# A change to a kernel

A Trainium2 kernel in Tile for eight cores. Each change is traced through the code before it is run; then its result is given, and at the end why.

## The inputs

From the reference program:

~~~python
D_MODEL = 1024
BATCH = 1
SEQ = 256
DEPTH = 1
GRID_W = 64
SSM_HEADS = 16
SSM_HEAD_DIM = 64
SSM_INNER = SSM_HEADS * SSM_HEAD_DIM
SSM_GROUPS = 2
SSM_STATE = 128
SSM_CONV = 5
SSM_CHUNK = 128
CONV_CH = SSM_INNER + 2 * SSM_GROUPS * SSM_STATE
ATTN_HEADS = 8
ATTN_KV_HEADS = 2
ATTN_HEAD_DIM = 128
ATTN_Q_WIDTH = ATTN_HEADS * ATTN_HEAD_DIM
ATTN_KV_WIDTH = ATTN_KV_HEADS * ATTN_HEAD_DIM
ATTN_Q_BLOCK = 128
ROPE_THETA = 10000.0
ROPE_AXIS_DIM = ATTN_HEAD_DIM // 2
N_BRANCHES = 2
Z_END = SSM_INNER
XBC_END = Z_END + CONV_CH
DTF_END = XBC_END + SSM_HEADS
DTB_END = DTF_END + SSM_HEADS
Q_END = DTB_END + ATTN_Q_WIDTH
K_END = Q_END + ATTN_KV_WIDTH
V_END = K_END + ATTN_KV_WIDTH
IN_COLS = V_END + N_BRANCHES * D_MODEL
SPLITS = [Z_END, XBC_END, DTF_END, DTB_END, Q_END, K_END, V_END]
N_EXPERTS = 32
TOP_K = 4
D_EXPERT = D_MODEL
SWIGLU_LIMIT = 7.0
SWIGLU_ALPHA = 1.702
MOE_BLOCK = 128
NORM_EPS = 1e-6
kernel_name = "hybrid_ssd_axial_gqa_moe_encoder"
~~~

The reference program's inputs, by name, type and shape, before any split over the cores:

~~~text
x: bfloat16 [1, 256, 1024]
g_mix: bfloat16 [1, 1024]
w_in: bfloat16 [1, 1024, 6176]
conv_w: bfloat16 [1, 5, 1536]
conv_b: bfloat16 [1, 1536]
dt_bias_f: bfloat16 [1, 16]
dt_bias_b: bfloat16 [1, 16]
a_log_f: bfloat16 [1, 16]
a_log_b: bfloat16 [1, 16]
d_skip: bfloat16 [1, 16]
g_ssm: bfloat16 [1, 1024]
q_norm_g: bfloat16 [1, 128]
k_norm_g: bfloat16 [1, 128]
w_br_ssm: bfloat16 [1, 1024, 1024]
w_br_attn: bfloat16 [1, 1024, 1024]
w_out: bfloat16 [1, 1024, 1024]
g_ffn: bfloat16 [1, 1024]
w_router: bfloat16 [1, 1024, 32]
b_router: bfloat16 [1, 32]
w_mlp1: bfloat16 [1, 32, 1024, 2048]
b_mlp1: bfloat16 [1, 32, 2048]
w_mlp2: bfloat16 [1, 32, 1024, 1024]
b_mlp2: bfloat16 [1, 32, 1024]
g_final: bfloat16 [1024]
~~~

## The kernel

This version passes the check below.

~~~python
import ml_dtypes
import numpy as np
import concourse.bass as bass
from concourse import mybir
BF = mybir.dt.bfloat16
H = mybir.dt.float16
F = mybir.dt.float32
U32 = mybir.dt.uint32
OP = mybir.AluOpType
AF = mybir.ActivationFunctionType
AX = mybir.AxisListType
CORES = ("core_a", "core_b", "hbm")
GROUPS = [list(range(8))]
EPS = 1e-6
CAP = 64
DEPTH = 3
RING_A = 26
RING_B = 6
GATES = (10, 13, 16)
def input_shard_spec():
    return {
        "w_mlp1": (None, CORES, None, None),
        "w_mlp2": (None, CORES, None, None),
        "b_mlp1": (None, CORES, None),
        "b_mlp2": (None, CORES, None),
        "dt_bias_f": (None, CORES),
        "dt_bias_b": (None, CORES),
        "a_log_f": (None, CORES),
        "a_log_b": (None, CORES),
        "d_skip": (None, CORES),
        "g_ssm": (None, CORES),
        "w_br_ssm": (None, None, CORES),
        "w_br_attn": (None, None, CORES),
        "w_out": (None, None, CORES),
    }
def const_tables():
    p = np.arange(128)
    ident = np.eye(128, dtype=np.float32)
    tri = (p[:, None] < p[None, :]).astype(np.float32)
    iota = np.broadcast_to(p.astype(np.float32)[None, :], (128, 128))
    t = np.arange(256)
    inv = (10000.0 ** (-np.arange(0, 64, 2, dtype=np.float32) / np.float32(64))).astype(np.float32)
    ar = (t // 64).astype(np.float32)[:, None] * inv
    ac = (t % 64).astype(np.float32)[:, None] * inv
    ang = np.stack([ar, ac], 1)
    cos = np.cos(ang).reshape(2, 128, 64).transpose(1, 0, 2).reshape(128, 128)
    sin = np.sin(ang).reshape(2, 128, 64).transpose(1, 0, 2).reshape(128, 128)
    sg = np.zeros((128, 2), np.float32)
    sg[0:2, 0] = 1.0
    sg[2:4, 0] = -1.0
    sg[2:4, 1] = 1.0
    blk = (p[:, None] // 4 == p[None, :] // 4).astype(np.float32)
    tabb = np.concatenate([ident, tri, blk, iota[:, 0:CAP]], 1).astype(ml_dtypes.bfloat16)
    tabf = np.concatenate([cos, sin, sg], 1).astype(np.float32)
    sel = np.zeros((4, 512), np.float32)
    for r in range(4):
        sel[r, r * 128:(r + 1) * 128] = 1.0
    selb = np.zeros((8, 640), np.float32)
    for q in range(8):
        selb[q, q * CAP:(q + 1) * CAP] = 1.0
    for i in range(128):
        selb[i % 4, 512 + i] = 1.0
    core = np.zeros((8, 8), np.float32)
    for r in range(8):
        core[r, 0:4] = 4 * r + np.arange(4)
        core[r, 4] = 1.0 if r == 0 else 0.0
    return tabb, tabf, sel, selb.astype(ml_dtypes.bfloat16), core
def kernel(tc, ins, outs):
    nc = tc.nc
    tabb_np, tabf_np, sel_np, selb_np, core_np = const_tables()
    tabb_d = nc.inline_tensor(tabb_np, name="ctabb")
    tabf_d = nc.inline_tensor(tabf_np, name="ctabf")
    sel_d = nc.inline_tensor(sel_np, name="cseltab")
    selb_d = nc.inline_tensor(selb_np, name="cselbtab")
    core_d = nc.inline_tensor(core_np, name="ccoretab")
    V, S, P, T = nc.vector, nc.scalar, nc.gpsimd, nc.tensor
    DD = mybir.DependencyInfo(mybir.DependencyClass.Sync, mybir.DependencyReason.DATA)
    with (
        tc.sbuf_pool(name="kp", bufs=1) as kp,
        tc.sbuf_pool(name="wt", bufs=1) as wt,
        tc.psum_pool(name="ps", bufs=8) as ps,
    ):
        def bank(shape, dt=F):
            return ps.tile(shape, dt, tag="b", name="b")
        def kt(name, shape, dt=F):
            return kp.tile(shape, dt, name=name)
        hist = []
        gate_on = []
        def load(out, in_):
            i = nc.sync.dma_start(out=out, in_=in_)
            if gate_on:
                tc.add_manual_dep(i.ins, gate_on.pop().ins.name, DD, reason="gate")
            hist.append(i)
            if len(hist) > DEPTH:
                tc.add_manual_dep(i.ins, hist[-1 - DEPTH].ins.name, DD, reason="throttle")
            return i
        x = kt("x", [128, 2, 1024], BF)
        tabb = kt("tabb", [128, 384 + CAP], BF)
        for a in range(2):
            load(x[:, a, :], ins["x"][0, a * 128:(a + 1) * 128, :])
        nc.scalar.dma_start(out=tabb[:], in_=tabb_d[:, :])
        tabf = kt("tabf", [128, 258])
        nc.scalar.dma_start(out=tabf[:], in_=tabf_d[:, :])
        pid = nc.sync.partition_id()
        ppid = nc.gpsimd.partition_id()
        g4, pg4 = pid // 4, ppid // 4
        mx_cm = tc.sbuf_pool(name="mx", bufs=1)
        mx = mx_cm.__enter__()
        def mt(name, shape, dt=F):
            return mx.tile(shape, dt, name=name)
        rows = kt("rows", [18, 128], BF)
        conv6 = kt("conv6", [6, 3, 128], BF)
        pv = kt("pv", [4, 2], BF)
        dskc = kt("dskc", [128, 1], BF)
        sel = mt("sel", [4, 512])
        selb = kt("selb", [8, 640], BF)
        nc.sync.dma_start(out=rows[0:8, :], in_=ins["g_mix"][0].rearrange("(k p) -> k p", p=128))
        P.dma_start(out=pv[0:2, 0:1], in_=ins["dt_bias_f"][0].rearrange("(h o) -> h o", o=1))
        P.dma_start(out=pv[2:4, 0:1], in_=ins["dt_bias_b"][0].rearrange("(h o) -> h o", o=1))
        P.dma_start(out=pv[0:2, 1:2], in_=ins["a_log_f"][0].rearrange("(h o) -> h o", o=1))
        P.dma_start(out=pv[2:4, 1:2], in_=ins["a_log_b"][0].rearrange("(h o) -> h o", o=1))
        P.dma_start(out=rows[8:16, :], in_=ins["g_ffn"][0].rearrange("(k p) -> k p", p=128))
        P.dma_start(out=rows[16:17, :], in_=ins["g_ssm"][:, :])
        P.dma_start(out=rows[17:18, :], in_=ins["g_ffn"][0:1, bass.ds(ppid * 128, 128)])
        cw, cb = ins["conv_w"][0], ins["conv_b"]
        def conv_loads():
            for src, r0, r1 in ((cw, 0, 5), (cb, 5, 6)):
                nc.sync.dma_start(out=conv6[r0:r1, 0, :], in_=src[:, bass.ds(pid * 128, 128)])
                nc.sync.dma_start(out=conv6[r0:r1, 1:3, :].unsqueeze(2), in_=src[:, 1024:1536].rearrange("j (b g c) -> j b g c", b=2, g=2)[:, :, bass.ds(g4, 1), :])
        win = ins["w_in"][0].rearrange("(k p) c -> p k c", p=128)
        mg_cm = tc.sbuf_pool(name="mg", bufs=1)
        mg = mg_cm.__enter__()
        def wload(name, parts, pool=mx):
            n = sum(w for _, w in parts)
            t = pool.tile([128, 8, n], BF, name=name)
            o = 0
            for off, w in parts:
                load(t[:, :, o:o + w], win[:, :, bass.ds(off, w)])
                o += w
            return t
        wdt = wload("wdt", [(pid * 2 + 2560, 2), (pid * 2 + 2576, 2)])
        conv_loads()
        wxs = wload("wxs", [(pid * 128 + 1024, 128)])
        wkv = wload("wkv", [(g4 * 128 + 3616, 128), (g4 * 128 + 3872, 128)])
        wq = wload("wq", [(pid * 128 + 2592, 128)])
        wBC = wload("wBC", [(g4 * 128 + 2048, 128), (g4 * 128 + 2304, 128)])
        wz = wload("wz", [(pid * 128, 128)])
        wg = wload("wg", [(pid * 128 + 4128, 128), (pid * 128 + 5152, 128)], mg)
        def late_loads():
            core = kt("core", [128, 8])
            P.dma_start(out=core[:], in_=core_d[bass.ds(ppid, 1), :].to_broadcast([128, 8]))
            wro = kt("wro", [128, 32], BF)
            P.dma_start(out=wro[:], in_=ins["w_router"][0, bass.ds(ppid * 128, 128), :])
            xo = kt("xo", [128, 2, 128], BF)
            P.dma_start(out=xo[:], in_=ins["x"][0].rearrange("(a p) d -> p a d", p=128)[:, :, bass.ds(ppid * 128, 128)])
            brt = kt("brt", [128, 32], BF)
            P.dma_start(out=brt[:], in_=ins["b_router"][0:1, :].to_broadcast([128, 32]))
            b1 = kt("b1", [8, 4, 2, 128], BF)
            for e in range(4):
                P.dma_start(out=b1[:, e, :, :], in_=ins["b_mlp1"][0, e].rearrange("(h q p) -> q h p", h=2, q=8))
            b2 = kt("b2", [4, 1024], BF)
            P.dma_start(out=b2[:], in_=ins["b_mlp2"][0])
            P.dma_start(out=selb[:], in_=selb_d[:, :])
            gfin = kt("gfin", [4, 256], BF)
            P.dma_start(out=gfin[:], in_=ins["g_final"][:].rearrange("(q d) -> q d", q=4))
            return core, wro, xo, brt, b1, b2, gfin
        wbs = kt("wbs", [128, 8, 128], BF)
        load(wbs[:], ins["w_br_ssm"][0].rearrange("(k p) c -> p k c", p=128))
        wba = kt("wba", [128, 8, 128], BF)
        load(wba[:], ins["w_br_attn"][0].rearrange("(k p) c -> p k c", p=128))
        wo = kt("wo", [128, 8, 128], BF)
        load(wo[:], ins["w_out"][0].rearrange("(k p) c -> p k c", p=128))
        chunks = []
        for e in range(4):
            chunks += [(e, 1, c, h) for c in range(4) for h in range(2)]
            chunks += [(e, 2, c, 0) for c in range(4)]
        wch = {}
        def load_chunks(lo, hi, pool, n):
            for e, m, c, h in chunks[lo:hi]:
                if m == 1:
                    t = pool.tile([128, 8, 256], BF, tag="w", bufs=n, name="w")
                    load(t[:], ins["w_mlp1"][0, e].rearrange("(k p) f -> p k f", p=128)[:, :, h * 1024 + c * 256:h * 1024 + c * 256 + 256])
                else:
                    t = pool.tile([128, 2, 1024], BF, tag="w", bufs=n, name="w")
                    load(t[:], ins["w_mlp2"][0, e].rearrange("(k p) f -> p k f", p=128)[:, 2 * c:2 * c + 2, :])
                wch[e, m, c, h] = t
        load_chunks(0, GATES[0], wt, RING_A)
        idb, tri, blkb, iota = tabb[:, 0:128], tabb[:, 128:256], tabb[:, 256:384], tabb[:, 384:384 + CAP]
        cos = tabf[:, 0:128].rearrange("p (b m) -> p b m", b=4)
        sin = tabf[:, 128:256].rearrange("p (b m) -> p b m", b=4)
        sgn = tabf[0:4, 256:258]
        idf_t = kt("idf", [128, 128])
        idh_t = kt("idh", [128, 128], H)
        ul = mt("ul", [128, 2, 128], H)
        V.tensor_copy(idf_t[:], idb)
        V.tensor_copy(idh_t[:], idb)
        V.tensor_tensor(ul[:, 0, :], tri, idb, op=OP.add)
        V.tensor_scalar(ul[:, 1, :], tri, -1.0, 1.0, op0=OP.mult, op1=OP.add)
        idf, idh, upm, lom = idf_t[:], idh_t[:], ul[:, 0, :], ul[:, 1, :]
        onesb = kt("onesb", [128, 128], BF)
        V.memset(onesb[:], 1.0)
        onesf = kt("onesf", [128, 128])
        V.memset(onesf[:], 1.0)
        nhalf = kt("nhalf", [128, 4])
        V.memset(nhalf[:], -0.5)
        on4 = mt("on4", [4, 256])
        V.memset(on4[:], 1.0)
        u3 = mt("u3", [128, 3, 260], H)
        V.memset(u3[:, :, 0:2], 0.0)
        V.memset(u3[:, :, 258:260], 0.0)
        def rstd(out, ssq, scale, n):
            P.tensor_scalar(out, ssq, scale, EPS, op0=OP.mult, op1=OP.add)
            P.tensor_tensor(out, out, nhalf[:, 0:n], op=OP.pow)
        ssx = kt("ssx", [128, 2])
        for a in range(2):
            junk = kp.tile([128, 1024], BF, tag="junk", bufs=1, name="junk")
            S.activation(junk[:], x[:, a, :], AF.Square, accum_out=ssx[:, a:a + 1])
        rx = kt("rx", [128, 2])
        rstd(rx[:], ssx[:], 1.0 / 1024, 2)
        xtb = []
        for kg in range(2):
            tp = bank([128, 4, 256], BF)
            xtb.append(tp)
        for a in range(2):
            for k in range(8):
                T.transpose(xtb[k // 4][:, k % 4, a * 128:(a + 1) * 128], x[:, a, k * 128:(k + 1) * 128], idb)
        colp = bank([128, 36], BF)
        T.transpose(colp[:, 0:18], rows[:], idb[0:18, 0:18])
        gcol = kt("gcol", [128, 18])
        V.tensor_copy(gcol[:], colp[:, 0:18])
        hT = mg.tile([128, 8, 256], H, name="hT")
        V.tensor_tensor(hT[:, 0:4, :], xtb[0][:], gcol[:, 0:4].unsqueeze(2).to_broadcast([128, 4, 256]), op=OP.mult)
        V.tensor_tensor(hT[:, 4:6, :], xtb[1][:, 0:2, :], gcol[:, 4:6].unsqueeze(2).to_broadcast([128, 2, 256]), op=OP.mult)
        for k in range(6, 8):
            S.activation(hT[:, k, :], xtb[1][:, k - 4, :], AF.Copy, scale=gcol[:, k:k + 1])
        rdg = mt("rdg", [128, 2, 128])
        Rp = bank([128, 256])
        for a in range(2):
            V.tensor_scalar(rdg[:, a, :], idf, rx[:, a:a + 1], None, op0=OP.mult)
            T.matmul(Rp[:, a * 128:(a + 1) * 128], lhsT=onesf[:], rhs=rdg[:, a, :], start=True, stop=True)
        R = mt("R", [128, 256])
        V.tensor_copy(R[:], Rp[:])
        for b in range(3):
            T.transpose(colp[:, 18 + 6 * b:24 + 6 * b], conv6[:, b, :], idb[0:6, 0:6])
        ccol = kt("ccol", [128, 18])
        V.tensor_copy(ccol[:], colp[:, 18:36])
        rxh = kt("rxh", [128, 2])
        P.tensor_scalar(rxh[:], rx[:], 0.5, None, op0=OP.mult)
        rxs = kt("rxs", [128, 2])
        P.tensor_scalar(rxs[:], rx[:], 128.0 ** -0.5, None, op0=OP.mult)
        rx2 = kt("rx2", [128, 2])
        P.tensor_tensor(rx2[:], rx[:], rx[:], op=OP.mult)
        pvf = kt("pvf", [4, 4])
        P.tensor_copy(pvf[:, 0:2], pv[:])
        S.activation(pvf[:, 2:3], pvf[:, 1:2], AF.Exp)
        P.tensor_scalar(pvf[:, 3:4], pvf[:, 2:3], -1.0, None, op0=OP.mult)
        cdiag = mt("cdiag", [128, 15, 128], H)
        def diags(b):
            for j in range(b * 5, b * 5 + 5):
                jc = 6 * (j // 5) + j % 5
                if b == 0:
                    V.tensor_scalar(cdiag[:, j, :], idh, ccol[:, jc:jc + 1], None, op0=OP.mult)
                else:
                    S.activation(cdiag[:, j, :], idh, AF.Copy, scale=ccol[:, jc:jc + 1])
        def proj_T(w, c0, n, out):
            for k in range(8):
                T.matmul(out, lhsT=w[:, k, c0:c0 + n], rhs=hT[:, k, :], start=k == 0, stop=k == 7)
        def proj_N(w, n, outs_):
            for a in range(2):
                for k in range(8):
                    T.matmul(outs_[a], lhsT=hT[:, k, a * 128:(a + 1) * 128], rhs=w[:, k, 0:n], start=k == 0, stop=k == 7)
        P.dma_start(out=sel[:], in_=sel_d[:, :])
        gqk = kt("gqk", [128, 2, 128], BF)
        P.dma_start(out=gqk[:, 0, :], in_=ins["q_norm_g"][0:1, :].to_broadcast([128, 128]))
        P.dma_start(out=gqk[:, 1, :], in_=ins["k_norm_g"][0:1, :].to_broadcast([128, 128]))
        for h in range(2):
            P.dma_start(out=dskc[h * 64:(h + 1) * 64, :], in_=ins["d_skip"][0:1, h:h + 1].to_broadcast([64, 1]))
        ptab = mt("ptab", [128, 2, 4, 2, 2, 32])
        for i in (1, 0):
            gv = gqk[:, i, :].rearrange("p (x m j) -> p x m j", x=2, m=2)
            for a in range(2):
                tv = ptab[:, i, 2 * a:2 * a + 2]
                cv = cos[:, 2 * a:2 * a + 2, :].unsqueeze(2).to_broadcast([128, 2, 2, 32])
                P.tensor_tensor(tv[:, :, 0, :, :], gv, cv, op=OP.mult)
                P.tensor_tensor(tv[:, :, 1, 1, :], gv[:, :, 0, :], sin[:, 2 * a:2 * a + 2, :], op=OP.mult)
                P.tensor_tensor(tv[:, :, 1, 0, :], gv[:, :, 1, :], sin[:, 2 * a:2 * a + 2, :], op=OP.mult)
        dsc = kt("dsc", [128, 1])
        P.tensor_copy(dsc[:], dskc[:])
        core, wro, xo, brt, b1, b2, gfin = late_loads()
        dtp = bank([4, 256])
        proj_T(wdt, 0, 4, dtp[:])
        dtx = mt("dtx", [4, 256])
        V.tensor_tensor(dtx[:], dtp[:], R[0:4, :], op=OP.mult)
        dt = mt("dt", [4, 256])
        S.activation(dt[:], dtx[:], AF.Softplus, bias=pvf[:, 0:1])
        diags(0)
        xbc = mt("xbc", [128, 3, 256], H)
        upp = {}
        def proj_u(b, w, c0):
            upp[b] = bank([128, 256])
            proj_T(w, c0, 128, upp[b][:])
            V.tensor_tensor(u3[:, b, 2:258], upp[b][:], R[:], op=OP.mult)
        def conv(b):
            cp = bank([128, 256])
            for j in range(5):
                T.matmul(cp[:], lhsT=cdiag[:, b * 5 + j, :], rhs=u3[:, b, j:j + 256], start=j == 0, stop=j == 4)
            S.activation(xbc[:, b, :], cp[:], AF.Silu, bias=ccol[:, 6 * b + 5:6 * b + 6])
        diags(1)
        diags(2)
        proj_u(0, wxs, 0)
        aa = mt("aa", [4, 256])
        V.tensor_scalar(aa[:], dt[:], pvf[:, 3:4], None, op0=OP.mult)
        pc = dtx
        V.tensor_tensor_scan(pc[:], on4[:], aa[:], 0.0, op0=OP.mult, op1=OP.add)
        vv = mt("vv", [4, 256])
        V.tensor_scalar(aa[:], aa[:], sgn[:, 1:2], None, op0=OP.mult)
        V.scalar_tensor_tensor(vv[:], pc[:], sgn[:, 0:1], aa[:], op0=OP.mult, op1=OP.add)
        kvp = bank([128, 2, 2, 128])
        for a in range(2):
            for k in range(8):
                T.matmul(kvp[:, :, a, :], lhsT=hT[:, k, a * 128:(a + 1) * 128], rhs=wkv[:, k, :].rearrange("p (i c) -> p i c", i=2), start=k == 0, stop=k == 7)
        conv(0)
        ssqk = mt("ssqk", [128, 2, 2])
        jq = mt("jq", [128, 128], BF)
        rqk = mt("rqk", [128, 2, 2])
        qkT = mt("qkT", [128, 2, 256])
        rotp = bank([128, 2, 256])
        tcp = bank([128, 2, 8])
        for a in range(2):
            T.transpose(tcp[:, a, 0:4], vv[:, a * 128:(a + 1) * 128], idf[0:4, 0:4])
            T.transpose(tcp[:, a, 4:8], dt[:, a * 128:(a + 1) * 128], idf[0:4, 0:4])
        tcol = mt("tcol", [128, 2, 8])
        V.tensor_copy(tcol[:], tcp[:])
        qts = {}
        def qk_front(i, src):
            for a in range(2):
                S.activation(jq[:], src[:, a, :], AF.Square, accum_out=ssqk[:, i, a:a + 1])
            P.tensor_tensor(rqk[:, i, :], ssqk[:, i, :], rx2[:], op=OP.mult)
            P.tensor_scalar(rqk[:, i, :], rqk[:, i, :], 1.0 / 128, EPS, op0=OP.mult, op1=OP.add)
            P.tensor_tensor(rqk[:, i, :], rqk[:, i, :], nhalf[:, 0:2], op=OP.pow)
            P.tensor_tensor(rqk[:, i, :], rqk[:, i, :], rx[:] if i else rxs[:], op=OP.mult)
            sv = src.rearrange("p a (x m j) -> p (a x) m j", x=2, m=2)
            t1 = mt("qt1%d" % i, [128, 4, 2, 32])
            V.tensor_tensor(t1[:], sv, ptab[:, i, :, 0, :, :], op=OP.mult)
            t2 = mt("qt2%d" % i, [128, 4, 2, 32])
            V.tensor_tensor(t2[:, :, 0, :], sv[:, :, 1, :], ptab[:, i, :, 1, 0, :], op=OP.mult)
            V.tensor_tensor(t2[:, :, 1, :], sv[:, :, 0, :], ptab[:, i, :, 1, 1, :], op=OP.mult)
            V.tensor_tensor(t1[:, :, 0, :], t1[:, :, 0, :], t2[:, :, 0, :], op=OP.subtract)
            V.tensor_tensor(t1[:, :, 1, :], t1[:, :, 1, :], t2[:, :, 1, :], op=OP.add)
            qts[i] = (t1, t2)
        def qk_back(i):
            t1, t2 = qts[i]
            rr = t2[:].rearrange("p x m j -> p (x m j)").rearrange("p (a c) -> p a c", a=2)
            for a in range(2):
                V.tensor_scalar(rr[:, a, :], t1[:, 2 * a:2 * a + 2, :, :].rearrange("p x m j -> p (x m j)"), rqk[:, i, a:a + 1], None, op0=OP.mult)
                T.transpose(rotp[:, i, a * 128:(a + 1) * 128], rr[:, a, :], idf)
        tneg = mt("tneg", [128, 2, 4])
        V.tensor_scalar(tneg[:], tcp[:, :, 0:4], -1.0, None, op0=OP.mult)
        qk_front(1, kvp[:, 0, :, :])
        qp = bank([128, 2, 128])
        proj_N(wq, 128, [qp[:, 0, :], qp[:, 1, :]])
        vbf = mt("vbf", [128, 2, 128], H)
        for a in range(2):
            S.activation(vbf[:, a, :], kvp[:, 1, a, :], AF.Copy, scale=rx[:, a:a + 1])
        proj_u(1, wBC, 0)
        qk_front(0, qp[:])
        qk_back(1)
        proj_u(2, wBC, 128)
        e2s = {}
        for h in range(2):
            rfb = bank([128, 2, 256])
            T.matmul(rfb[:, 0, :], lhsT=sel[0:4, h * 128:(h + 1) * 128], rhs=vv[:], start=True, stop=True)
            T.matmul(rfb[:, 1, :], lhsT=sel[0:4, (2 + h) * 128:(3 + h) * 128], rhs=vv[:], start=True, stop=True)
            for a in range(2):
                e1 = mx.tile([128, 256], F, tag="e1", bufs=2, name="e1")
                if h:
                    S.activation(e1[:], rfb[:, 1, :], AF.Identity, bias=tneg[:, a, 3:4])
                else:
                    V.tensor_scalar(e1[:], rfb[:, 1, :], tcol[:, a, 2:3], None, op0=OP.subtract)
                e2 = mx.tile([128, 256], F, tag="e2", bufs=4, name="e2")
                V.scalar_tensor_tensor(e2[:], rfb[:, 0, :], tcol[:, a, h:h + 1], e1[:], op0=OP.subtract, op1=OP.min)
                e2s[h, a] = e2
        conv(1)
        qk_back(0)
        S.activation(qkT[:], rotp[:], AF.Copy)
        conv(2)
        xsT, BT, CT = xbc[:, 0, :], xbc[:, 1, :], xbc[:, 2, :]
        zp = bank([128, 256])
        proj_T(wz, 0, 128, zp[:])
        zr = mt("zr", [128, 256])
        V.tensor_tensor(zr[:], zp[:], R[:], op=OP.mult)
        zs = mt("zs", [128, 256])
        S.activation(zs[:], zr[:], AF.Silu)
        sps = []
        nm = mt("nm", [128, 2, 2])
        for a in range(2):
            sp = bank([128, 256])
            T.matmul(sp[:], lhsT=qkT[:, 0, a * 128:(a + 1) * 128], rhs=qkT[:, 1, :], start=True, stop=True)
            V.tensor_reduce(nm[:, a, 0:1], sp[:], axis=AX.X, op=OP.max, negate=True)
            sps.append(sp)
        cb3 = []
        for a in range(2):
            cbp = bank([128, 256])
            T.matmul(cbp[:], lhsT=BT[:, a * 128:(a + 1) * 128], rhs=CT, start=True, stop=True)
            t = mt("cb3_%d" % a, [128, 3, 128])
            dg = cbp[:, a * 128:(a + 1) * 128]
            S.activation(t[:, 0, :], cbp[:, (1 - a) * 128:(2 - a) * 128], AF.Copy)
            V.tensor_tensor(t[:, 1, :], dg, upm, op=OP.mult)
            V.tensor_tensor(t[:, 2, :], dg, lom, op=OP.mult)
            cb3.append(t)
        xtp = bank([128, 2, 128], H)
        for a in range(2):
            T.transpose(xtp[:, a, :], xsT[:, a * 128:(a + 1) * 128], idh)
        xdt = mt("xdt", [128, 2, 2, 2, 64], H)
        for a in range(2):
            V.tensor_tensor(
                xdt[:, a, :, :, :],
                xtp[:, a, :].rearrange("p (h c) -> p h c", h=2).unsqueeze(1).to_broadcast([128, 2, 2, 64]),
                tcol[:, a, 4:8].rearrange("p (d h) -> p d h", d=2).unsqueeze(3).to_broadcast([128, 2, 2, 64]), op=OP.mult)
        pes, kk = [], {}
        for a in range(2):
            pe = mx.tile([128, 256], F, tag="pe", bufs=2, name="pe")
            S.activation(pe[:], sps[a][:], AF.Exp, bias=nm[:, a, 0:1], accum_out=nm[:, a, 1:2])
            pes.append(pe)
        def km_of(h, a):
            e2 = e2s[h, a]
            S.activation(e2[:], e2[:], AF.Exp)
            km = mx.tile([128, 3, 128], H, tag="km", bufs=4, name="km")
            P.tensor_tensor(km[:, 0, :], e2[:, (1 - a) * 128:(2 - a) * 128], cb3[a][:, 0, :], op=OP.mult)
            V.tensor_tensor(km[:, 1:3, :], e2[:, a * 128:(a + 1) * 128].unsqueeze(1).to_broadcast([128, 2, 128]), cb3[a][:, 1:3, :], op=OP.mult)
            kk[h, a] = km
        yp = bank([128, 256])
        def y_of(h):
            o = yp[h * 64:(h + 1) * 64, :]
            for l in range(2):
                ol = o[:, l * 128:(l + 1) * 128]
                T.matmul(ol, lhsT=xdt[:, l, 0, h, :], rhs=kk[h, l][:, 1, :], start=True, stop=False)
                T.matmul(ol, lhsT=xdt[:, l, 1, h, :], rhs=kk[h, l][:, 2, :], start=False, stop=False)
                s = 1 - l
                d = 0 if s < l else 1
                T.matmul(ol, lhsT=xdt[:, s, d, h, :], rhs=kk[h, s][:, 0, :], start=False, stop=True)
        km_of(0, 0)
        V.reciprocal(nm[:, :, 1], nm[:, :, 1])
        pbs = []
        for a in range(2):
            pb = mx.tile([128, 256], H, tag="pb", bufs=2, name="pb")
            V.tensor_scalar(pb[:], pes[a][:], nm[:, a, 1:2], None, op0=OP.mult)
            pbs.append(pb)
        ptp = bank([128, 2, 256], H)
        for a in range(2):
            for s in range(2):
                T.transpose(ptp[:, s, a * 128:(a + 1) * 128], pbs[a][:, s * 128:(s + 1) * 128], idh)
        km_of(0, 1)
        pT = mt("pT", [128, 2, 256], H)
        S.activation(pT[:], ptp[:], AF.Copy)
        y_of(0)
        km_of(1, 0)
        op_ = bank([128, 256])
        for s in range(2):
            T.matmul(op_[:], lhsT=vbf[:, s, :], rhs=pT[:, s, :], start=s == 0, stop=s == 1)
        km_of(1, 1)
        pay = kt("pay", [128, 516], H)
        S.activation(pay[:, 256:512], op_[:], AF.Copy)
        y_of(1)
        yd = mt("yd", [128, 256])
        V.scalar_tensor_tensor(yd[:], xsT, dsc[:, 0:1], yp[:], op0=OP.mult, op1=OP.add)
        yg = mt("yg", [128, 256])
        V.tensor_tensor(yg[:], yd[:], zs[:], op=OP.mult)
        ysq = mt("ysq", [128, 256], BF)
        S.activation(ysq[:], yg[:], AF.Square)
        V.tensor_scalar(pay[:, 0:256], yg[:], gcol[:, 16:17], None, op0=OP.mult)
        sqp = bank([128, 2])
        for a in range(2):
            T.matmul(sqp[:, a:a + 1], lhsT=ysq[:, a * 128:(a + 1) * 128], rhs=onesb[:, 0:1], start=True, stop=True)
        sq4 = pay[:, 512:516].bitcast(BF).rearrange("p (a t) -> p a t", a=2)
        V.tensor_copy(sq4[:, :, 0], sqp[:])
        V.tensor_tensor(sq4[:, :, 1], sqp[:], sq4[:, :, 0], op=OP.subtract)
        gp = bank([128, 2, 256])
        proj_N(wg, 256, [gp[:, 0, :], gp[:, 1, :]])
        gate = kt("gate", [128, 2, 256])
        for a in range(2):
            S.activation(gate[:, a, :], gp[:, a, :], AF.Tanh, scale=rxh[:, a:a + 1])
        xop = bank([128, 256], BF)
        for a in range(2):
            T.transpose(xop[:, a * 128:(a + 1) * 128], xo[:, a, :], idb)
        xoT = kt("xoT", [128, 256], BF)
        tc.keep_in_program_order(S.copy(xoT[:], xop[:]))
        wrg = kt("wrg", [128, 32])
        tc.keep_in_program_order(V.tensor_scalar(wrg[:], wro[:], gcol[:, 17:18], None, op0=OP.mult))
        mg_cm.__exit__(None, None, None)
        mx_cm.__exit__(None, None, None)
        po_cm = tc.sbuf_pool(name="po", bufs=1, reuse_waits="tile")
        po = po_cm.__enter__()
        cur = [po]
        def pt(name, shape, dt=F):
            return cur[0].tile(shape, dt, name=name)
        tick = kt("tick", [1, 1])
        def sent():
            gate_on.append(tc.keep_in_program_order(P.memset(tick[:], 0.0)))
        def allgather(dst, src, pattern):
            with tc.collective(replica_groups=GROUPS, shared_outs=[dst], sems=1) as cc:
                (recv,) = cc.sems
                inc = cc.remote_dma_broadcast_einops(dst, src, remote_sem=recv, repeat=pattern)
                sent()
                cc.wait_inc(recv, inc, acquire=[dst])
        yall = pt("yall", [128, 8, 516], H)
        x2h = pt("x2h", [128, 2, 1024], H)
        xg = pt("xg", [128, 8, 4 * CAP], H)
        Sg = pt("Sg", [128, 2, 4, CAP], H)
        Sw = pt("Sw", [128, 2, 4, 2, CAP], H)
        SwT = pt("SwT", [128, 4, 256], H)
        wlT = pt("wlT", [4, 256], BF)
        wb_cm = tc.sbuf_pool(name="wb", bufs=1, reuse_waits="tile")
        wb = wb_cm.__enter__()
        p1_cm = tc.sbuf_pool(name="p1", bufs=1, reuse_waits="tile")
        cur[0] = p1_cm.__enter__()
        allgather(yall[:], pay[:], "R p f -> S p R f")
        load_chunks(GATES[0], GATES[1], wt, RING_A)
        ssy = pt("ssy", [128, 2])
        V.tensor_reduce(ssy[:], yall[:, :, 512:516].bitcast(BF).rearrange("p r (a t) -> p a r t", a=2), axis=AX.XY, op=OP.add)
        ry = pt("ry", [128, 2])
        rstd(ry[:], ssy[:], 1.0 / 1024, 2)
        bsp = bank([128, 2, 128])
        bap = bank([128, 2, 128])
        for a in range(2):
            for k in range(8):
                T.matmul(bap[:, a, :], lhsT=yall[:, k, 256 + a * 128:384 + a * 128], rhs=wba[:, k, :], start=k == 0, stop=k == 7)
        for a in range(2):
            for k in range(8):
                T.matmul(bsp[:, a, :], lhsT=yall[:, k, a * 128:128 + a * 128], rhs=wbs[:, k, :], start=k == 0, stop=k == 7)
        m1 = pt("m1", [128, 2, 128])
        m2 = pt("m2", [128, 2, 128])
        mb = pt("mb", [128, 2, 128], H)
        V.scalar_tensor_tensor(m2[:], gate[:, :, 128:256], 1.0, bap[:], op0=OP.add, op1=OP.mult)
        mtp = bank([128, 256], H)
        for a in range(2):
            V.scalar_tensor_tensor(m1[:, a, :], gate[:, a, 0:128], 1.0, bsp[:, a, :], op0=OP.add, op1=OP.mult)
            V.scalar_tensor_tensor(mb[:, a, :], m1[:, a, :], ry[:, a:a + 1], m2[:, a, :], op0=OP.mult, op1=OP.add)
            T.transpose(mtp[:, a * 128:(a + 1) * 128], mb[:, a, :], idh)
        mT = pt("mT", [128, 256], H)
        V.tensor_copy(mT[:], mtp[:])
        mall = pt("mall", [128, 8, 256], H)
        allgather(mall[:], mT[:], "R p f -> S p R f")
        load_chunks(GATES[1], GATES[2], wt, RING_A)
        dtT = bank([128, 256])
        for k in range(8):
            T.matmul(dtT[:], lhsT=wo[:, k, :], rhs=mall[:, k, :], start=k == 0, stop=k == 7)
        dp = bank([128, 2, 128])
        def dmm(a):
            for k in range(8):
                T.matmul(dp[:, a, :], lhsT=mall[:, k, a * 128:(a + 1) * 128], rhs=wo[:, k, :], start=k == 0, stop=k == 7)
        dmm(0)
        x2T = pt("x2T", [128, 256])
        V.scalar_tensor_tensor(x2T[:], dtT[:], 0.5, xoT[:], op0=OP.mult, op1=OP.add)
        sqT = pt("sqT", [128, 256], BF)
        S.activation(sqT[:], x2T[:], AF.Square)
        lgp = bank([128, 2, 33])
        for a in range(2):
            T.matmul(lgp[:, a, 0:32], lhsT=x2T[:, a * 128:(a + 1) * 128], rhs=wrg[:], start=True, stop=True)
            T.matmul(lgp[:, a, 32:33], lhsT=sqT[:, a * 128:(a + 1) * 128], rhs=onesb[:, 0:1], start=True, stop=True)
        dmm(1)
        dl = pt("dl", [128, 2, 128], H)
        S.activation(dl[:], dp[:], AF.Copy, scale=0.5)
        lgs = pt("lgs", [128, 66])
        V.tensor_copy(lgs[:], lgp[:].rearrange("p a e -> p (a e)"))
        lgall = pt("lgall", [128, 8, 66])
        dall = pt("dall", [128, 2, 8, 128], H)
        with tc.collective(replica_groups=GROUPS, shared_outs=[lgall[:], dall[:]], sems=2) as cc:
            s0, s1 = cc.sems
            i0 = cc.remote_dma_broadcast_einops(lgall[:], lgs[:], remote_sem=s0, repeat="R p f -> S p R f")
            i1 = cc.remote_dma_broadcast_einops(dall[:], dl[:], remote_sem=s1, repeat="R p a c -> S p a R c")
            sent()
            cc.wait_inc(s0, i0, acquire=[lgall[:]])
            cc.wait_inc(s1, i1, acquire=[dall[:]])
        load_chunks(GATES[2], RING_A, wt, RING_A)
        load_chunks(RING_A, RING_A + RING_B, wb, RING_B)
        load_chunks(RING_A + RING_B, 48, wt, RING_A)
        lgt = pt("lgt", [128, 2, 33])
        V.tensor_reduce(lgt[:].rearrange("p a e -> p (a e)"), lgall[:].rearrange("p r f -> p f r"), axis=AX.X, op=OP.add)
        r2 = kt("r2", [128, 2])
        rstd(r2[:], lgt[:, :, 32], 1.0 / 1024, 2)
        lg = pt("lg", [128, 2, 32])
        top = pt("top", [128, 2, 8])
        tix = pt("tix", [128, 2, 8], U32)
        for a in range(2):
            V.scalar_tensor_tensor(lg[:, a, :], lgt[:, a, 0:32], r2[:, a:a + 1], brt[:], op0=OP.mult, op1=OP.add)
        V.tensor_tensor(x2h[:, 0, :], x[:, 0, :], dall[:, 0, :, :].rearrange("p r c -> p (r c)"), op=OP.add)
        P.tensor_tensor(x2h[:, 1, :], x[:, 1, :], dall[:, 1, :, :].rearrange("p r c -> p (r c)"), op=OP.add)
        for a in range(2):
            V.max(top[:, a, :], lg[:, a, :])
        for a in range(2):
            V.max_index(tix[:, a, :], top[:, a, :], lg[:, a, :])
        tif = pt("tif", [128, 2, 4])
        V.tensor_copy(tif[:], tix[:, :, 0:4])
        ntop = pt("ntop", [128, 2])
        V.tensor_scalar(ntop[:], top[:, :, 0], -1.0, None, op0=OP.mult)
        tw = pt("tw", [128, 2, 4])
        tsum = pt("tsum", [128, 2])
        for a in range(2):
            S.activation(tw[:, a, :], top[:, a, 0:4], AF.Exp, bias=ntop[:, a:a + 1], accum_out=tsum[:, a:a + 1])
        eq = pt("eq", [128, 2, 4, 4])
        for a in range(2):
            V.tensor_tensor(eq[:, a, :, :], tif[:, a, :].unsqueeze(1).to_broadcast([128, 4, 4]), core[:, 0:4].unsqueeze(2).to_broadcast([128, 4, 4]), op=OP.is_equal)
        mskb = pt("mskb", [128, 2, 4], BF)
        V.tensor_reduce(mskb[:], eq[:], axis=AX.X, op=OP.max)
        posp = bank([128, 2, 4])
        T.matmul(posp[:, 0, :], lhsT=tri, rhs=mskb[:, 0, :], start=True, stop=True)
        T.matmul(posp[:, 1, :], lhsT=onesb[:], rhs=mskb[:, 0, :], start=True, stop=False)
        T.matmul(posp[:, 1, :], lhsT=tri, rhs=mskb[:, 1, :], start=False, stop=True)
        mr = pt("mr", [128, 2, 4], H)
        V.tensor_tensor(mr[:], mskb[:], r2[:].unsqueeze(2).to_broadcast([128, 2, 4]), op=OP.mult)
        pos = pt("pos", [128, 2, 4], BF)
        V.tensor_copy(pos[:], posp[:])
        eqm = pt("eqm", [128, 8, CAP], H)
        V.tensor_tensor(eqm[:], iota.unsqueeze(1).to_broadcast([128, 8, CAP]), pos[:].rearrange("p a j -> p (a j)").unsqueeze(2).to_broadcast([128, 8, CAP]), op=OP.is_equal)
        V.tensor_tensor(Sg[:].rearrange("p a j s -> p (a j) s"), eqm[:], mr[:].rearrange("p a j -> p (a j)").unsqueeze(2).to_broadcast([128, 8, CAP]), op=OP.mult)
        for kg in range(4):
            gpn = bank([128, 2, 4 * CAP])
            for k2 in range(2):
                k = kg * 2 + k2
                for a in range(2):
                    T.matmul(gpn[:, k2, :], lhsT=x2h[:, a, k * 128:(k + 1) * 128], rhs=Sg[:, a, :, :].rearrange("p j s -> p (j s)"), start=a == 0, stop=a == 1)
            if kg % 2:
                for k2 in range(2):
                    k = kg * 2 + k2
                    S.activation(xg[:, k, :], gpn[:, k2, :], AF.Copy, scale=gcol[:, 8 + k:9 + k])
            else:
                V.tensor_tensor(xg[:, 2 * kg:2 * kg + 2, :], gpn[:], gcol[:, 8 + 2 * kg:10 + 2 * kg].unsqueeze(2).to_broadcast([128, 2, 4 * CAP]), op=OP.mult)
        kpo = tc.keep_in_program_order
        kpo(V.reciprocal(tsum[:], tsum[:]))
        V.tensor_tensor(tw[:], tw[:], tsum[:].unsqueeze(2).to_broadcast([128, 2, 4]), op=OP.mult)
        for a in range(2):
            V.tensor_tensor(eq[:, a, :, :], eq[:, a, :, :], tw[:, a, :].unsqueeze(1).to_broadcast([128, 4, 4]), op=OP.mult)
        wl = pt("wl", [128, 2, 4])
        V.tensor_reduce(wl[:], eq[:], axis=AX.X, op=OP.add)
        wlh = pt("wlh", [128, 8], H)
        V.tensor_scalar(wlh[:], wl[:].rearrange("p a j -> p (a j)"), 0.5, None, op0=OP.mult)
        for d in range(2):
            V.tensor_tensor(Sw[:, :, :, d, :].rearrange("p a j s -> p (a j) s"), eqm[:], wlh[:].unsqueeze(2).to_broadcast([128, 8, CAP]), op=OP.mult)
        for jp in range(2):
            swp = bank([128, 2, 256], H)
            for j in range(2):
                for a in range(2):
                    T.transpose(swp[:, j, a * 128:(a + 1) * 128], Sw[:, a, 2 * jp + j, :, :].rearrange("p d s -> p (d s)"), idh)
            V.tensor_copy(SwT[:, 2 * jp:2 * jp + 2, :], swp[:])
        wlb = pt("wlb", [128, 2, 4], BF)
        V.tensor_copy(wlb[:], wl[:])
        wtp = bank([4, 256], BF)
        for a in range(2):
            T.transpose(wtp[:, a * 128:(a + 1) * 128], wlb[:, a, :], idb)
        V.tensor_copy(wlT[:], wtp[:])
        p1_cm.__exit__(None, None, None)
        p2_cm = tc.sbuf_pool(name="p2", bufs=1, reuse_waits="tile")
        p2 = p2_cm.__enter__()
        cur[0] = p2
        part = pt("part", [128, 2, 1024], BF)
        idr = pt("idr", [128, 128], H)
        V.tensor_scalar(idr[:], idh, core[:, 4:5], None, op0=OP.mult)
        gff = pt("gff", [128, 256])
        gfp = bank([128, 256])
        T.matmul(gfp[:], lhsT=selb[0:4, 512:640], rhs=gfin[:], start=True, stop=True)
        V.tensor_copy(gff[:], gfp[:])
        def swiglu(gu):
            act = p2.tile([128, 8, CAP], H, tag="act", bufs=2, name="act")
            gc = p2.tile([128, 8, CAP], F, tag="gc", bufs=1, name="gc")
            V.tensor_scalar(gc[:], gu[0][:], 7.0, None, op0=OP.min)
            th = p2.tile([128, 8, CAP], F, tag="th", bufs=1, name="th")
            S.activation(th[:], gc[:], AF.Tanh, scale=0.851)
            uc = p2.tile([128, 8, CAP], F, tag="uc", bufs=1, name="uc")
            V.tensor_scalar(uc[:], gu[1][:], 7.0, -7.0, op0=OP.min, op1=OP.max)
            V.scalar_tensor_tensor(th[:], th[:], 1.0, gc[:], op0=OP.add, op1=OP.mult)
            V.scalar_tensor_tensor(act[:], uc[:], 1.0, th[:], op0=OP.add, op1=OP.mult)
            return act
        acts, yes, ybs = {}, {}, {}
        def m1(e, c):
            if c == 0:
                acts[e] = [bank([128, 8, CAP]) for _ in range(2)]
                for h in range(2):
                    T.matmul(acts[e][h][:].rearrange("p q s -> p (q s)"), lhsT=b1[:, e, h, :], rhs=selb[:, 0:512], start=True, stop=False)
            for h in range(2):
                for q in range(2):
                    for k in range(8):
                        T.matmul(acts[e][h][:, 2 * c + q, :], lhsT=wch[e, 1, c, h][:, k, q * 128:(q + 1) * 128], rhs=xg[:, k, e * CAP:(e + 1) * CAP], start=False, stop=c == 3 and q == 1 and k == 7)
            if c == 3:
                acts[e] = swiglu(acts[e])
        def m2(e, fs):
            for f in fs:
                if f == 0:
                    ybs[e] = bank([128, 512])
                for n in range(2):
                    T.matmul(ybs[e][n * 64:(n + 1) * 64, :], lhsT=acts[e][:, f, :], rhs=wch[e, 2, f // 2, 0][:, f % 2, n * 512:(n + 1) * 512], start=f == 0, stop=f == 7)
            if 7 in fs:
                yes[e] = p2.tile([128, 512], BF, tag="ye", bufs=4, name="ye")
                if e < 3:
                    S.copy(yes[e][:], ybs[e][:])
                else:
                    V.tensor_copy(yes[e][:, 0:256], ybs[e][:, 0:256])
                    S.copy(yes[e][:, 256:512], ybs[e][:, 256:512])
        an = [(a, n) for a in range(2) for n in range(2)]
        cps = {}
        def comb(e, a, n, last=False):
            T.matmul(cps[a, n][:], lhsT=SwT[n * 64:(n + 1) * 64, e, a * 128:(a + 1) * 128], rhs=yes[e][n * 64:(n + 1) * 64, :], start=False, stop=last)
        with tc.manual_schedule(engines={mybir.EngineType.PE}):
            for e in range(4):
                for c in range(4):
                    m1(e, c)
                    if e and c:
                        m2(e - 1, ([0, 1, 2], [3, 4, 5], [6, 7])[c - 1])
            for a, n in an:
                cps[a, n] = bank([128, 512])
                T.matmul(cps[a, n][:], lhsT=wlT[:, a * 128:(a + 1) * 128], rhs=b2[:, n * 512:(n + 1) * 512], start=True, stop=False)
                T.matmul(cps[a, n][:], lhsT=idr[:], rhs=x2h[:, a, n * 512:(n + 1) * 512], start=False, stop=False)
            for e in range(3):
                for a, n in an:
                    comb(e, a, n)
            m2(3, range(8))
            for a, n in an:
                comb(3, a, n, True)
                ns = slice(n * 512, (n + 1) * 512)
                if n:
                    S.copy(part[:, a, ns], cps[a, n][:])
                else:
                    V.tensor_copy(part[:, a, ns], cps[a, n][:])
        blkf = pt("blkf", [128, 128])
        V.tensor_copy(blkf[:], blkb)
        epsc = pt("epsc", [128, 1])
        V.memset(epsc[:], EPS)
        dmy = pt("dmy", [128, 1])
        kpo(S.activation(dmy[:], epsc[:], AF.Sqrt))
        fin = pt("fin", [128, 8, 256], BF)
        with tc.collective(replica_groups=GROUPS, shared_outs=[fin[:]], sems=1) as cc:
            (recv,) = cc.sems
            inc = 0
            for a in range(2):
                inc += cc.remote_dma_broadcast_einops(fin[a * 64:(a + 1) * 64, :, :], part[:, a, :], remote_sem=recv, rearrange="R (S p) (q d) -> S (p q) R d", sizes={"q": 4})
            cc.wait_inc(recv, inc, acquire=[fin[:]])
        fsp = bank([128, 256])
        for r in range(8):
            T.matmul(fsp[:], lhsT=idb, rhs=fin[:, r, :], start=r == 0, stop=r == 7)
        fq = pt("fq", [128, 4])
        jf = pt("jf", [128, 256])
        S.activation(jf[:], fsp[:], AF.Square, accum_out=fq[:, 0:1])
        fqp = bank([128, 1])
        T.matmul(fqp[:], lhsT=blkf[:], rhs=fq[:, 0:1], start=True, stop=True)
        S.activation(fq[:, 1:2], fqp[:], AF.Sqrt, scale=1.0 / 1024, bias=epsc[:, 0:1])
        V.reciprocal(fq[:, 2:3], fq[:, 1:2])
        fo = pt("fo", [128, 256], BF)
        V.scalar_tensor_tensor(fo[:], fsp[:], fq[:, 2:3], gff[:], op0=OP.mult, op1=OP.mult)
        fall = pt("fall", [128, 8, 256], BF)
        with tc.collective(replica_groups=GROUPS, shared_outs=[fall[0:64], fall[64:128]], sems=2) as cc:
            hs = [slice(0, 64), slice(64, 128)]
            inc = [cc.remote_dma_broadcast_einops(fall[hs[a]], fo[hs[a]], remote_sem=cc.sems[a], repeat="R p f -> S p R f") for a in range(2)]
            for a in range(2):
                cc.wait_inc(cc.sems[a], inc[a], acquire=[fall[hs[a]]])
        for a in range(2):
            nc.sync.dma_start(out=outs[0][0][a * 128:(a + 1) * 128].rearrange("(r p) (q d) -> (p q) r d", r=8, q=4), in_=fall[a * 64:(a + 1) * 64])
        p2_cm.__exit__(None, None, None)
        wb_cm.__exit__(None, None, None)
        po_cm.__exit__(None, None, None)
~~~

## The check

Each version is built for the chip and then run in the instruction-level simulator with its race detector on. The run must end, and the outputs must be finite and agree with the reference within bounds. A version can fail by a data race, a semaphore race, a deadlock, NaN or inf, wrong values, a read of memory that it has not written, or a refusal by the build. The simulator fills memory that was never written with NaN and refuses most reads of bytes that still belong to an earlier tile. Tile gives a tile its slot at its first write; tiles of one tag take their slots in the order in which the code first writes them, while other ready work may be reordered; a deadlock over slots is found when the kernel is built.

## Change 1, to the kernel above

~~~diff
--- before.py
+++ after.py
@@ -13,6 +13,7 @@
 GROUPS = [list(range(8))]
 EPS = 1e-6
 CAP = 64
+BASE = 64
 DEPTH = 3
 RING_A = 26
 RING_B = 6
@@ -50,7 +51,8 @@
     sg[2:4, 0] = -1.0
     sg[2:4, 1] = 1.0
     blk = (p[:, None] // 4 == p[None, :] // 4).astype(np.float32)
-    tabb = np.concatenate([ident, tri, blk, iota[:, 0:CAP]], 1).astype(ml_dtypes.bfloat16)
+    first = np.where(iota[:, 0:CAP] < BASE, iota[:, 0:CAP], 999.0)
+    tabb = np.concatenate([ident, tri, blk, first, iota[:, 0:CAP]], 1).astype(ml_dtypes.bfloat16)
     tabf = np.concatenate([cos, sin, sg], 1).astype(np.float32)
     sel = np.zeros((4, 512), np.float32)
     for r in range(4):
@@ -95,7 +97,7 @@
                 tc.add_manual_dep(i.ins, hist[-1 - DEPTH].ins.name, DD, reason="throttle")
             return i
         x = kt("x", [128, 2, 1024], BF)
-        tabb = kt("tabb", [128, 384 + CAP], BF)
+        tabb = kt("tabb", [128, 384 + 2 * CAP], BF)
         for a in range(2):
             load(x[:, a, :], ins["x"][0, a * 128:(a + 1) * 128, :])
         nc.scalar.dma_start(out=tabb[:], in_=tabb_d[:, :])
@@ -189,6 +191,7 @@
         cos = tabf[:, 0:128].rearrange("p (b m) -> p b m", b=4)
         sin = tabf[:, 128:256].rearrange("p (b m) -> p b m", b=4)
         sgn = tabf[0:4, 256:258]
+        iota_f = tabb[:, 384 + CAP:384 + 2 * CAP]
         idf_t = kt("idf", [128, 128])
         idh_t = kt("idh", [128, 128], H)
         ul = mt("ul", [128, 2, 128], H)
@@ -607,9 +610,12 @@
         T.matmul(posp[:, 0, :], lhsT=tri, rhs=mskb[:, 0, :], start=True, stop=True)
         T.matmul(posp[:, 1, :], lhsT=onesb[:], rhs=mskb[:, 0, :], start=True, stop=False)
         T.matmul(posp[:, 1, :], lhsT=tri, rhs=mskb[:, 1, :], start=False, stop=True)
-        mr = pt("mr", [128, 2, 4], H)
+        cntp = bank([128, 4])
+        for a in range(2):
+            T.matmul(cntp[:], lhsT=onesb[:], rhs=mskb[:, a, :], start=a == 0, stop=a == 1)
+        mr = kt("mr", [128, 2, 4], H)
         V.tensor_tensor(mr[:], mskb[:], r2[:].unsqueeze(2).to_broadcast([128, 2, 4]), op=OP.mult)
-        pos = pt("pos", [128, 2, 4], BF)
+        pos = kt("pos", [128, 2, 4], BF)
         V.tensor_copy(pos[:], posp[:])
         eqm = pt("eqm", [128, 8, CAP], H)
         V.tensor_tensor(eqm[:], iota.unsqueeze(1).to_broadcast([128, 8, CAP]), pos[:].rearrange("p a j -> p (a j)").unsqueeze(2).to_broadcast([128, 8, CAP]), op=OP.is_equal)
@@ -633,10 +639,14 @@
             V.tensor_tensor(eq[:, a, :, :], eq[:, a, :, :], tw[:, a, :].unsqueeze(1).to_broadcast([128, 4, 4]), op=OP.mult)
         wl = pt("wl", [128, 2, 4])
         V.tensor_reduce(wl[:], eq[:], axis=AX.X, op=OP.add)
-        wlh = pt("wlh", [128, 8], H)
+        wlh = kt("wlh", [128, 8], H)
         V.tensor_scalar(wlh[:], wl[:].rearrange("p a j -> p (a j)"), 0.5, None, op0=OP.mult)
         for d in range(2):
             V.tensor_tensor(Sw[:, :, :, d, :].rearrange("p a j s -> p (a j) s"), eqm[:], wlh[:].unsqueeze(2).to_broadcast([128, 8, CAP]), op=OP.mult)
+        cmax = kt("cmax", [128, 1])
+        V.tensor_reduce(cmax[:], cntp[:], axis=AX.X, op=OP.max)
+        cint = kt("cint", [1, 1], mybir.dt.int32)
+        V.tensor_copy(cint[:], cmax[0:1, :])
         for jp in range(2):
             swp = bank([128, 2, 256], H)
             for j in range(2):
@@ -660,13 +670,13 @@
         gfp = bank([128, 256])
         T.matmul(gfp[:], lhsT=selb[0:4, 512:640], rhs=gfin[:], start=True, stop=True)
         V.tensor_copy(gff[:], gfp[:])
-        def swiglu(gu):
-            act = p2.tile([128, 8, CAP], H, tag="act", bufs=2, name="act")
-            gc = p2.tile([128, 8, CAP], F, tag="gc", bufs=1, name="gc")
+        def swiglu_tiles():
+            return (p2.tile([128, 8, CAP], H, tag="act", bufs=2, name="act"), p2.tile([128, 8, CAP], F, tag="gc", bufs=1, name="gc"),
+                    p2.tile([128, 8, CAP], F, tag="th", bufs=1, name="th"), p2.tile([128, 8, CAP], F, tag="uc", bufs=1, name="uc"))
+        def swiglu(gu, tl=None):
+            act, gc, th, uc = tl or swiglu_tiles()
             V.tensor_scalar(gc[:], gu[0][:], 7.0, None, op0=OP.min)
-            th = p2.tile([128, 8, CAP], F, tag="th", bufs=1, name="th")
             S.activation(th[:], gc[:], AF.Tanh, scale=0.851)
-            uc = p2.tile([128, 8, CAP], F, tag="uc", bufs=1, name="uc")
             V.tensor_scalar(uc[:], gu[1][:], 7.0, -7.0, op0=OP.min, op1=OP.max)
             V.scalar_tensor_tensor(th[:], th[:], 1.0, gc[:], op0=OP.add, op1=OP.mult)
             V.scalar_tensor_tensor(act[:], uc[:], 1.0, th[:], op0=OP.add, op1=OP.mult)
@@ -700,6 +710,57 @@
         cps = {}
         def comb(e, a, n, last=False):
             T.matmul(cps[a, n][:], lhsT=SwT[n * 64:(n + 1) * 64, e, a * 128:(a + 1) * 128], rhs=yes[e][n * 64:(n + 1) * 64, :], start=False, stop=last)
+        count = nc.values_load(cint[0:1, 0:1], min_val=0, max_val=256)
+        def overflow():
+            gu = [bank([128, 8, CAP]) for _ in range(2)]
+            y2 = bank([128, 512])
+            tl = swiglu_tiles()
+            with tc.If(count > BASE):
+                wbuf = yall[:].rearrange("p a b -> p (a b)")
+                wb1 = wbuf[:, 0:2048].bitcast(BF).rearrange("p (k f) -> p k f", k=8)
+                wb2 = wbuf[:, 2048:4096].bitcast(BF).rearrange("p (k f) -> p k f", k=2)
+                sc = part[:].rearrange("p a c -> p (a c)").bitcast(H)
+                xg2 = sc[:, 0:512].rearrange("p (k s) -> p k s", k=8)
+                sg2 = sc[:, 512:640].rearrange("p (a s) -> p a s", a=2)
+                sw2 = sc[:, 640:896].rearrange("p (a d s) -> p a d s", a=2, d=2)
+                eq2 = sc[:, 896:1024].rearrange("p (a s) -> p a s", a=2)
+                swt2 = sc[:, 1024:1280]
+                ye2 = sc[:, 1280:1792]
+                pos2 = sc[:, 1792:1794]
+                for e in range(4):
+                    for lo in range(BASE, 256, CAP):
+                        V.tensor_scalar(pos2, pos[:, :, e], float(lo), None, op0=OP.subtract)
+                        V.tensor_tensor(eq2, iota_f.unsqueeze(1).to_broadcast([128, 2, CAP]), pos2.unsqueeze(2).to_broadcast([128, 2, CAP]), op=OP.is_equal)
+                        V.tensor_tensor(sg2, eq2, mr[:, :, e].unsqueeze(2).to_broadcast([128, 2, CAP]), op=OP.mult)
+                        wlv = wlh[:].rearrange("p (a j) -> p a j", a=2)[:, :, e]
+                        for d in range(2):
+                            V.tensor_tensor(sw2[:, :, d, :], eq2, wlv.unsqueeze(2).to_broadcast([128, 2, CAP]), op=OP.mult)
+                        gp2 = gu[0]
+                        for k in range(8):
+                            for a in range(2):
+                                T.matmul(gp2[:, k, :], lhsT=x2h[:, a, k * 128:(k + 1) * 128], rhs=sg2[:, a, :], start=a == 0, stop=a == 1)
+                        V.tensor_tensor(xg2, gp2[:], gcol[:, 8:16].unsqueeze(2).to_broadcast([128, 8, CAP]), op=OP.mult)
+                        sp2 = y2[:, 0:128].bitcast(H)
+                        for a in range(2):
+                            T.transpose(sp2[:, a * 128:(a + 1) * 128], sw2[:, a, :, :].rearrange("p d s -> p (d s)"), idh)
+                        V.tensor_copy(swt2, sp2)
+                        for h in range(2):
+                            T.matmul(gu[h][:].rearrange("p q s -> p (q s)"), lhsT=b1[:, e, h, :], rhs=selb[:, 0:512], start=True, stop=False)
+                        for c in range(4):
+                            for h in range(2):
+                                nc.sync.dma_start(out=wb1, in_=ins["w_mlp1"][0, e].rearrange("(k p) f -> p k f", p=128)[:, :, h * 1024 + c * 256:h * 1024 + c * 256 + 256])
+                                for q in range(2):
+                                    for k in range(8):
+                                        T.matmul(gu[h][:, 2 * c + q, :], lhsT=wb1[:, k, q * 128:(q + 1) * 128], rhs=xg2[:, k, :], start=False, stop=c == 3 and q == 1 and k == 7)
+                        act2 = swiglu(gu, tl)
+                        for c in range(4):
+                            nc.sync.dma_start(out=wb2, in_=ins["w_mlp2"][0, e].rearrange("(k p) f -> p k f", p=128)[:, 2 * c:2 * c + 2, :])
+                            for f in (2 * c, 2 * c + 1):
+                                for n in range(2):
+                                    T.matmul(y2[n * 64:(n + 1) * 64, :], lhsT=act2[:, f, :], rhs=wb2[:, f % 2, n * 512:(n + 1) * 512], start=f == 0, stop=f == 7)
+                        V.tensor_copy(ye2, y2[:])
+                        for a, n in an:
+                            T.matmul(cps[a, n][:], lhsT=swt2[n * 64:(n + 1) * 64, a * 128:(a + 1) * 128], rhs=ye2[n * 64:(n + 1) * 64, :], start=False, stop=False)
         with tc.manual_schedule(engines={mybir.EngineType.PE}):
             for e in range(4):
                 for c in range(4):
@@ -713,6 +774,7 @@
             for e in range(3):
                 for a, n in an:
                     comb(e, a, n)
+            overflow()
             m2(3, range(8))
             for a, n in an:
                 comb(3, a, n, True)
~~~

### Trace

1. Hunks in order.
 - `BASE = 64` is added beside `CAP = 64`.
 - `tabb` gains a 64-column block `first` ahead of `iota`. The tile becomes `[128, 512]`, and `iota_f` names columns 448:512.
 - A PSUM bank `cntp` is added, with two matmuls. `mr`, `pos` and `wlh` move from `p1` to `kp`.
 - `cmax` and `cint` are added in `kp`.
 - `swiglu` takes its four tiles as an argument.
 - `nc.values_load(cint...)` and `overflow()` are added. The latter holds three banks, one tile set, and an `If` that uses `yall` and `part` as scratch.
 - The call stands between the `comb` loops for e = 0..2 and `m2(3, ...)`, inside `manual_schedule`.

2. Table. The unchanged `iota` slice 384:448 now holds `first`. Does this alter selection? `np.where(iota < 64, iota, 999.0)` over columns 0..63 returns 0..63 everywhere, so `first` equals the old table. `iota_f` ends at column 512, the tile's width, and `tabb_d` has the same 512 columns, all loaded by one DMA. The values are unchanged.

3. Counts. `cntp` gets `onesb.T @ mskb` for a=0 with start=True, then for a=1 with start=False, over all 128 partitions and 4 columns. Every row holds the token count per local expert. The bank is fresh, and no other group opens in it. `cmax` reduces the four columns, and `cint` converts row 0 to int32. Both are written before `values_load` reads `cint[0:1, 0:1]`. The maximum possible count is 256, inside `min_val=0, max_val=256`.

4. Could holding `cntp` starve the PSUM ring? It lives from the position matmuls to the `cmax` reduce. The `gpn` banks are released by V and S reads, and `swp` comes after. Eight slots serve one long holder and short ones, and the `cmax` reduce needs no bank that is still to come. No cycle forms.

5. Moved lifetimes. Inside the `If`, `pos`, `mr` and `wlh` are read after `p1_cm.__exit__`. All three now come from `kt`, hence `kp`, which stays open to the end. `Sg`, `Sw`, `x2h` and `yall` belong to `po`, which is also still open. `eq` and `eqm` are not used by the branch. `gcol`, `b1`, `selb` and `iota_f` are all in `kp`. No stale tile is read.

6. Space, in bytes per partition, late phase.
 - `wt` 26 × 4096 = 106496. `wb` 6 × 4096 = 24576.
 - `po`: 8256 + 4096 + 4096 + 1024 + 2048 + 2048 + 512 = 22080.
 - `p2`: `part` 4096, `idr` 256, `gff` 1024, `act` 2048, `gc`/`th`/`uc` 6144, `ye` 4096, `blkf` 512, `fin` 4096, `jf` 1024, `fo` 512, `fall` 4096, three small ones 96: 28000.
 - `kp` before: branch weights 6144, `x` 4096, `b1` and `b2` 4096, `junk` 2048, `gate` 2048, `selb` 1280, `tabb` 896, `tabf` and `pay` 1056 each, `conv6` 768, `idf` and `onesf` 1024, `idh` and `onesb` 512, `rows` 256, `xo` and `xoT` 1024, `gfin` and `gqk` 1024, and about 1400 of small tiles: about 28700.
 - Total about 209850 of the about 208 KiB usable that the Trainium skill's SBUF page gives. Growth is 128 for `tabb` and five 32-byte tiles: 288. About 2800 remain. The early phase, with `mx` and `mg` near 72500, totals about 207700 and also takes 288. It fits.

7. PSUM at `overflow()`. The four `cps` banks are live. `acts[3]` banks were read by `swiglu`, and `ybs[2]` was copied to `yes[2]`. `gu` and `y2` make seven, and `ybs[3]`, first written after the branch, makes eight. Even without early release of `y2` the count equals the pool's eight. `fsp` and `fqp` come after the `cps` copies. No slot deadlock.

8. SBUF tags. `act` has two slots: act0, act1, act2, act3, then the branch's tile. The fifth needs act2's slot, whose last reader is `m2(2, [6, 7])`, in m1(3,3)'s trip, before the branch. act3 stays for `m2(3)`. `gc`, `th` and `uc` have one slot each, freed by the last `swiglu`. The tiles are asked for outside the `If` and are reused on all 12 trips (four experts, lo = 64, 128, 192).

9. Do the chunk loads cross the branch badly? Chunks 44..47, read by `m2(3)`, take `wt` slots of chunks that belong to experts 0 and 1 and were finished long before. Those SP loads are traced earlier, and nothing they wait for lies after the branch.

10. Branch body, first trip e=0, lo=64.
 - Scratch in `part`, 2048 fp16 elements: ranges 0:512, 512:640, 640:896, 896:1024, 1024:1280, 1280:1792, 1792:1794. They are disjoint.
 - `yall` has 4128 elements per partition; `wb1` uses 0:2048 (8×256), `wb2` 2048:4096 (2×1024).
 - `pos` holds integers up to 255, exact in bf16.
 - `gp2` is `gu[0]`: each k opens with first_mm and closes with a=1 before the next k opens. Does the next first_mm damage k's sums? The Trainium skill's PSUM page says only bits are cleared, not data, so the finished columns survive. The bias matmul with start=True covers all 512 columns.
 - `sp2` is 128 fp32 columns viewed as 256 fp16, equal to the transpose's input dtype, contiguous and even.
 - `y2` halves occupy partitions 0:64 and 64:128, separate quadrants, each starting at f=0.
 - The `cps` matmuls use start=False after the start=True group wrote all 512 columns, so they add.

 The last trip, e=3, lo=192, repeats on the same buffers, ordered by tracked accesses.

11. Operand legality. Every V instruction has at most one PSUM tensor input: `xg2` reads `gp2` and SBUF `gcol`, and the copies read one. DMAs touch SBUF only. GpSimd gets no PSUM operand.

12. `yall` as a DMA target: could a peer's remote write still arrive? `cc.wait_inc(recv, inc, acquire=[dst])` was met for the whole `yall` before its matmuls, and no later broadcast targets it. The buffer is local from then on.

13. If the branch is not taken, is anything unwritten read later? `part` is written over both halves and both a by the final copies before the broadcast. `gu`, `y2` and the tile set have no reader outside. `cps` only loses additions of zero. The earlier version dropped positions of 64 and above and agreed with the reference, so counts above 64 are absent or harmless. No collective lies inside, so cores may differ in direction.

14. Can an `If` stand inside `manual_schedule` for PE, and are slot waits first made inside an untaken branch kept for later users such as `part`? The printed lines do not show this. PE order as written has no dependence on a later instruction.

15. Weighing. No certain fault was found. The riskiest new access is the weight DMA into `yall`, closed by `acquire=[dst]` on the first gather and by Tile's tracking of its matmul readers. The remaining risk is the builder's treatment of a conditional inside the manual PE schedule. The forecast is a pass.

Verdict before the run: it passes the check (chance of passing: 70 in 100).

### Result

The version passed the check.

## Why change 1 passed

A near version deadlocked:

~~~text
concourse.bass_interp.DeadlockException: Deadlock detected!
Tile act_1767 (needed by I-1599, BassTileConditionalBlock from kernel.py::715) is waiting for a slot of tag 'act' (without tag= or offset=, a tile's tag is its name) of pool 'p2' (bufs=2); only 1 of that tag's slots is held (by act_1560), but this control-flow block can't start until as many are free as its body uses.
If the tiles on a line above must be live at the same time, raise bufs= for their tag or give some of them another tag.
Core 0, ins I-4025, InstMatmult from kernel.py::701 deadlocked waiting for instruction I-1599, BassTileConditionalBlock from kernel.py::715 to start in instruction I-4025
[cut]
~~~

From that version to this one (the hunks that bear on the fault; one other is left out):

~~~diff
--- before.py
+++ after.py
@@ -671,11 +671,11 @@
         T.matmul(gfp[:], lhsT=selb[0:4, 512:640], rhs=gfin[:], start=True, stop=True)
         V.tensor_copy(gff[:], gfp[:])
-        def swiglu(gu):
-            act = p2.tile([128, 8, CAP], H, tag="act", bufs=2, name="act")
-            gc = p2.tile([128, 8, CAP], F, tag="gc", bufs=1, name="gc")
+        def swiglu_tiles():
+            return (p2.tile([128, 8, CAP], H, tag="act", bufs=2, name="act"), p2.tile([128, 8, CAP], F, tag="gc", bufs=1, name="gc"),
+                    p2.tile([128, 8, CAP], F, tag="th", bufs=1, name="th"), p2.tile([128, 8, CAP], F, tag="uc", bufs=1, name="uc"))
+        def swiglu(gu, tl=None):
+            act, gc, th, uc = tl or swiglu_tiles()
             V.tensor_scalar(gc[:], gu[0][:], 7.0, None, op0=OP.min)
-            th = p2.tile([128, 8, CAP], F, tag="th", bufs=1, name="th")
             S.activation(th[:], gc[:], AF.Tanh, scale=0.851)
-            uc = p2.tile([128, 8, CAP], F, tag="uc", bufs=1, name="uc")
             V.tensor_scalar(uc[:], gu[1][:], 7.0, -7.0, op0=OP.min, op1=OP.max)
             V.scalar_tensor_tensor(th[:], th[:], 1.0, gc[:], op0=OP.add, op1=OP.mult)
@@ -713,4 +713,7 @@
         count = nc.values_load(cint[0:1, 0:1], min_val=0, max_val=256)
         def overflow():
+            gu = [bank([128, 8, CAP]) for _ in range(2)]
+            y2 = bank([128, 512])
+            tl = swiglu_tiles()
             with tc.If(count > BASE):
                 wbuf = yall[:].rearrange("p a b -> p (a b)")
@@ -751,6 +753,5 @@
                                     for k in range(8):
                                         T.matmul(gu[h][:, 2 * c + q, :], lhsT=wb1[:, k, q * 128:(q + 1) * 128], rhs=xg2[:, k, :], start=False, stop=c == 3 and q == 1 and k == 7)
-                        act2 = swiglu(gu)
-                        y2 = bank([128, 512])
+                        act2 = swiglu(gu, tl)
                         for c in range(4):
                             nc.sync.dma_start(out=wb2, in_=ins["w_mlp2"][0, e].rearrange("(k p) f -> p k f", p=128)[:, 2 * c:2 * c + 2, :])
~~~

The easiest place to break was the `act` tag, which has `bufs=2`. `acts[3]` still holds one slot when `overflow()` is reached, because `m2(3, range(8))` reads it afterwards. Only one slot can be free for the branch.

The line that keeps this right is `tl = swiglu_tiles()`, placed before `with tc.If(count > BASE):`, together with `act2 = swiglu(gu, tl)`. The body then uses a single `act` tile, rewritten on all 12 trips (four experts, `lo` = 64, 128, 192).

In the near version `act2 = swiglu(gu)` asked for a new `act` tile on each trip. The rule comes from the message: the block "can't start until as many are free as its body uses". One slot was held by `act_1560`, which is `acts[3]`, the only `act` tile that PE still reads after the block. The one free slot was not enough, so the body, with a new tile on each trip, used both. The PE matmul I-4025, from line 701, is the matmul in `m2` (the message's line 715 is the `If`, and 701 is 14 lines above it), and of the `m2` calls only `m2(3, ...)` stands after the block in the manual PE order. It waited for block I-1599, which waited for the slot that this matmul's group would release. That is the cycle.

In the passing version act2's slot is free after `m2(2, [6, 7])`, and one is enough. The printed result does not show whether the branch was taken, so its arithmetic counts as not run.

On a chip. No chip run of this version is shown, and a pass in the simulator leaves that open.

The trace in hindsight. The forecast was right. Step 8 decided it: two `act` slots, one kept for `m2(3)`, one freed before the branch, one branch tile reused on 12 trips. It did not state the message's rule, that for the tag `act` this block "can't start until as many are free as its body uses".

Step 6 is false in "about 1400 of small tiles": with 32-byte padding the remaining `kp` tiles come to 864. Hence `kp` is 28192, the late total 209344, not "about 209850", and "About 2800 remain" should be about 3200. The early total, with `mx` and `mg` at 72480, is 207168, not "about 207700". It still fits.

The pass settles the first of step 14's two doubts: a conditional is accepted inside this manual PE schedule. The second, on slot waits first made inside an untaken branch, stays open, because the result does not show which way the branch went. Step 14 rested on builder behaviour that is not printed.

To carry over. When a Tile conditional is put between a tile's last write and its later reader, count the slots per tag that the whole body uses against those still held across it. Asking for one tile set before the `If` and reusing it on every trip keeps that count at one.
